# A change to a kernel

A Trainium2 kernel in raw Bass. Each change is traced through the code before it is run; then its result is given, and at the end why.

## The inputs

From the reference program:

~~~python
D_MODEL = 1024
BATCH = 1
SEQ = 512
DEPTH = 1
GRID_W = 64
CTX_LEN = 256
N_DIR = 2
N_MOD = 6
NORM_EPS = 1e-6
RWKV_HEAD = 64
RWKV_HEADS = 8
D_RWKV = RWKV_HEADS * RWKV_HEAD
LORA_W = 64
LORA_A = 64
LORA_G = 128
RWKV_COLS = 3 * D_RWKV + LORA_W + LORA_A + LORA_G
GN_EPS = 64e-5
MLSTM_HEADS = 4
MLSTM_DQK = 64
MLSTM_DV = 128
D_MLSTM_QK = MLSTM_HEADS * MLSTM_DQK
D_MLSTM = MLSTM_HEADS * MLSTM_DV
MLSTM_CHUNK = 64
IN_SIZES = (RWKV_COLS, 2 * D_MLSTM_QK, D_MLSTM, N_DIR * MLSTM_HEADS, N_DIR * MLSTM_HEADS, D_MLSTM, D_MODEL, D_MODEL)
IN_COLS = RWKV_COLS + 2 * D_MLSTM_QK + 2 * D_MLSTM + 2 * N_DIR * MLSTM_HEADS + 2 * D_MODEL
PEER_HEADS = 8
N_KEYS = 128
N_EXPERTS = N_KEYS * N_KEYS
PEER_TOPK = 16
PEER_QDIM = 256
KEY_DIM = PEER_QDIM // 2
PEER_BLOCK = 128
kernel_name = "hybrid_rwkv7_mlstm_peer_dit_layer"
~~~

The reference program's inputs, by name, type and shape:

~~~text
x: float32 [1, 512, 1024]
c: float32 [1, 1024]
ctx: float32 [1, 256, 1024]
c_ctx: float32 [1024]
ada_w: float32 [1, 1024, 6144]
ada_b: float32 [1, 6144]
norm1_g: float32 [1, 1024]
w_in: float32 [1, 1024, 5392]
rwkv_conv: float32 [1, 3, 1792]
rwkv_w0: float32 [1, 2, 512]
rwkv_w_up: float32 [1, 2, 64, 512]
rwkv_a0: float32 [1, 2, 512]
rwkv_a_up: float32 [1, 2, 64, 512]
rwkv_g_up: float32 [1, 128, 512]
rwkv_k_k: float32 [1, 512]
rwkv_k_a: float32 [1, 512]
rwkv_r_k: float32 [1, 512]
rwkv_ln_w: float32 [1, 512]
rwkv_ln_b: float32 [1, 512]
mlstm_conv: float32 [1, 3, 512]
mlstm_i_b: float32 [1, 2, 4]
mlstm_f_b: float32 [1, 2, 4]
mlstm_norm_g: float32 [1, 512]
w_branch_a: float32 [1, 512, 1024]
w_branch_b: float32 [1, 512, 1024]
w_out: float32 [1, 1024, 1024]
norm2_g: float32 [1, 1024]
peer_wq: float32 [1, 1024, 2048]
peer_keys: float32 [1, 8, 2, 128, 128]
peer_u: float32 [1, 16384, 1024]
peer_v: float32 [1, 16384, 1024]
final_g: float32 [1024]
~~~

## The kernel

This version passes the check below. Parts that the changes do not touch are left out, as marked.

~~~python
from contextlib import ExitStack
import numpy as np
import concourse.bass as bass
from concourse import mybir
F32 = mybir.dt.float32
F32R = mybir.dt.float32r
U32 = mybir.dt.uint32
ALU = mybir.AluOpType
ACT = mybir.ActivationFunctionType
AX = mybir.AxisListType
P = 128
D = 1024
KT = D // P
# ... lines 14 to 16 left out
N_MOD = 6
# ... lines 18 to 20 left out
RW_TILES = 14
# ... lines 22 to 25 left out
MH = 4
DQK, DV = 64, 128
MC = 128
GROWS = 36
QK_TILES = 4
PH, NK, TOPK = 8, 128, 16
class Count:
    def __init__(self, eng, sem):
        self.eng, self.sem, self.n = eng, sem, 0
    def __call__(self, ins):
        ins.then_inc(self.sem, 1)
        self.n += 1
        self.eng.wait_ge(self.sem, self.n)
class Steps:
    def __init__(self, sem, names):
        self.sem, self.names = sem, list(names)
    def start(self, eng):
        eng.sem_inc(self.sem, 1)
    def wait(self, eng, i, name):
        eng.wait_ge(self.sem, i * len(self.names) + (self.names.index(name) + 2))
    def wait_last(self, eng, i):
        eng.wait_ge(self.sem, i * len(self.names) + 1)
    def mark(self, ins):
        ins.then_inc(self.sem, 1)
def product(pe, out, wh, wl, xh, xl, first, last):
    pe.matmul(out, wh, xh, start=first, stop=False)
    pe.matmul(out, wl, xh, start=False, stop=False)
    return pe.matmul(out, wh, xl, start=False, stop=last)
class Buffers:
    def __init__(self):
        self.used = []
    def semaphore(self, nc, name):
        s = nc.alloc_semaphore(name)
        self.used.append(s)
        return s
    def clear_semaphores(self, nc):
        nc.clear_and_free_semaphores(self.used)
        self.used = []
        nc.all_engine_barrier()
def alloc(nc, ctx, side="left"):
    def sb(name, shape, dt=F32):
        return ctx.enter_context(nc.sbuf_tensor(name, shape, dt, side=side))
    return sb
MOD_W = 512
MOD_TILES = N_MOD * D // MOD_W
MOD_FIRST = 2 * D // MOD_W
PER = MOD_W // P
LAG = 3
# ... lines 74 to 80 stand in the diff
            return b.semaphore(nc, name)
        def psum(name, shape):
            return ctx.enter_context(nc.psum_tensor(name, shape, F32))
        cc = sb("cc", [P, KT, 2])
        th = sb("cc_th", [P, KT, 2])
        g1 = sb("g1", [P, KT])
        bias = sb("ada_bias", [P, N_MOD * KT])
        scale = sb("scale1", [P, 2, KT])
        raw = sb("mod_raw", [P, PER, 2])
        raw2 = sb("mod_raw2", [P, LATE])
        silu_x = sb("silu_x", [P, D])
        ring = sb("win_ring", [P, 2, KT, P])
        wh, wl = sb("win_hi", [P, 2, KT, P], F32R), sb("win_lo", [P, 2, KT, P], F32R)
        cw = sb("conv_r", [P, RW_TILES, 3])
        cq = sb("conv_q", [P, QK_TILES, 3])
        h, xx, xc = b.h, b.acc, b.fC[:, 0:KT, :]
        ada = (b.fX[:, 0:KT, :], h[:, :, 0:MOD_W])
        flat_q = b.qX[:].rearrange("p a t -> p (a t)")
        rs = flat_q[:, D:D + TX + TC]
        ada_rows = [b.fX[:, KT + 2 * r:KT + 2 * r + 2, :].rearrange("p a t -> p (a t)") for r in range(3)]
        ada_rows.append(flat_q[:, 0:D])
        silu_c = b.qC[:].rearrange("p a t -> p (a t)")
        junk = h[:, 0:D // TC, TX:]
        row = b.fC[0:2, KT:KT + 6, :].rearrange("p (n a) t -> p n (a t)", a=2)
        flat_v = b.vM[:].rearrange("p n h v -> p (n h v)")
        sq = flat_v[:, 0:4 * (TX + TC)].rearrange("p (s n t) -> p s n t", s=2, n=2)
        late = flat_v[:, 0:2 * D].rearrange("p (s d) -> p s d", s=2)
        ps_x = psum("ps_px", [P, 2, TX])
        ps_c = [psum(f"ps_pc{k}", [P, 512]) for k in range(2)]
        ps_row = [psum(f"ps_row{k}", [P, MOD_W]) for k in range(2)]
        ps_b = psum("ps_bc", [P, 2, 512])
        ps_mod = ps_c[1]
        small_in, x_in, h_out, const_in, conv_in = sem("fr_small"), sem("fr_x"), sem("fr_h_out"), sem("fr_const"), sem("fr_conv")
        ada_in = [sem(f"fr_ada{k}") for k in range(2)]
        row_in = [sem(f"fr_row{k}") for k in range(PER)]
        tanh_done, silu_done, bc_mm, bc_out = sem("fr_tanh"), sem("fr_silu"), sem("fr_bc_mm"), sem("fr_bc_out")
        sq_done, paired, sum_mm, root_done = sem("fr_sq"), sem("fr_paired"), sem("fr_sum"), sem("fr_root")
        ada_mm, row_out, turned_mm = sem("fr_ada_mm"), sem("fr_row_out"), sem("fr_turned")
        scaled, h_hi, h_lo, h_done = sem("fr_scaled"), sem("fr_h_hi"), sem("fr_h_lo"), sem("fr_h_done")
        dve = sem("fr_dve")
        ring_in = [sem(f"proj_in{k}") for k in range(2)]
        mm_done = [sem(f"proj_mm{k}") for k in range(2)]
        centre = [sem(f"proj_centre{k}") for k in range(2)]
        taps = [sem(f"proj_taps{k}") for k in range(2)]
        w_hi = [sem(f"proj_w_hi{k}") for k in range(2)]
        w_lo = [sem(f"proj_w_lo{k}") for k in range(2)]
        one, col_done = sem("proj_vec"), sem("proj_col")
        late_in = [sem(f"mod2_in{k}") for k in range(2)]
        late_done = sem("mod2_done")
# ... lines 130 to 136 stand in the diff
            sp.dma_start(b.ident[:], a["ident"]).then_inc(small_in, 16)
            sp.dma_start(g1[:], a["norm1_g"]).then_inc(small_in, 16)
            sp.dma_start(bias[:], a["ada_b"]).then_inc(small_in, 16)
            sp.dma_start(ada[0], a["ada_w"][ORDER[0]]).then_inc(ada_in[0], 16)
            sp.dma_start(xx[:], a["xT"]).then_inc(x_in, 16)
            sp.dma_start(xc, a["ctxT"]).then_inc(x_in, 16)
            sp.dma_start(ada[1], a["ada_w"][ORDER[1]]).then_inc(ada_in[1], 16)
            for k in range(2):
                sp.dma_start(ring[:, k], a["w_rw"][k]).then_inc(ring_in[k], 16)
            sp.wait_ge(ada_mm, 1)
            sp.dma_start(ada[0], a["ada_w"][ORDER[2]]).then_inc(ada_in[0], 16)
            for r in range(PER):
                sp.dma_start(ada_rows[r], a["ada_rows"][r]).then_inc(row_in[r], 16)
            sp.dma_start(cw[:], a["rwkv_conv"]).then_inc(conv_in, 16)
            sp.dma_start(cq[:], a["mlstm_conv"]).then_inc(conv_in, 16)
            sp.dma_start(b.masks[:], a["rwkv_masks"]).then_inc(const_in, 16)
            sp.dma_start(b.unit[:], a["unit"]).then_inc(const_in, 16)
            sp.dma_start(b.block_ones[:], a["block_ones"]).then_inc(const_in, 16)
            sp.dma_start(b.w_gates[:], a["w_gates"]).then_inc(const_in, 16)
            sp.dma_start(b.wa_up[:], a["wa_up"]).then_inc(const_in, 16)
            sp.dma_start(b.rw_vecs[:], a["rw_vecs"]).then_inc(const_in, 16)
            sp.dma_start(b.rwo_vecs[:], a["rwo_vecs"]).then_inc(const_in, 16)
            def late_row(n):
                if n >= 2:
                    sp.wait_ge(late_done, n - 1)
                sp.dma_start(late[:, n % 2], a["ada_rows"][PER + n]).then_inc(late_in[n % 2], 16)
            for k in range(2):
                sp.wait_ge(w_lo[k], 1)
                sp.dma_start(ring[:, k], a["w_rw"][2 + k]).then_inc(ring_in[k], 16)
            sp.wait_ge(root_done, 3)
            for n in range(2):
                late_row(n)
            for j in range(0, KT, 2):
                sp.wait_ge(h_done, j + 2)
                sp.dma_start(h_dram[:, j:j + 2], xx[:, j:j + 2]).then_inc(h_out, 16)
            for t in range(4, RW_TILES + QK_TILES):
                sp.wait_ge(w_lo[t % 2], t // 2)
                sp.dma_start(ring[:, t % 2], a["w_rw"][t]).then_inc(ring_in[t % 2], 16)
                for n in range(2 * t - 6, 2 * t - 4):
                    late_row(n)
            for n in range(2 * (RW_TILES + QK_TILES) - 6, LATE):
                late_row(n)
            sp.wait_ge(h_out, 16 * (KT // 2))
            sp.wait_ge(const_in, 112)
        @block.gpsimd
        def _(g):
            def rest(i, k):
                g.wait_ge(w_hi[k], i + 1)
                g.tensor_tensor(wl[:, k], ring[:, k], wh[:, k], ALU.subtract).then_inc(w_lo[k], 1)
            def column_order(j):
                g.wait_ge(h_done, j + 1)
                g.tensor_copy(h[:, j, 0:TX].rearrange("p (w r) -> p w r", r=ROWS),
                              xx[:, j].rearrange("p (r w) -> p w r", w=GRID_W)).then_inc(col_done, 1)
# ... lines 190 to 198 left out
        def _(act):
# ... lines 200 to 217 left out
            act.activation(rs[:, 0:TX], ps_x[:, 0], ACT.Ln, bias=b.eps[:, 0:1], scale=1.0 / D).then_inc(root_done, 1)
            act.activation(rs[:, TX:], ps_c[0][:, 0:TC], ACT.Ln, bias=b.eps[:, 0:1], scale=1.0 / D).then_inc(root_done, 1)
# ... lines 220 to 227 left out
            def high(j):
                act.wait_ge(scaled, 2 * j + 2)
                for s, (lo, hi) in enumerate(halves):
                    m = act.activation(b.hh[:, j, lo:hi], value(j)[s], ACT.Identity, bias=b.mod[:, j, s:s + 1])
                m.then_inc(h_hi, 1)
            def whole(j):
                act.wait_ge(h_lo, j + 1)
                for s in range(2):
                    m = act.activation(value(j)[s], value(j)[s], ACT.Identity, bias=b.mod[:, j, s:s + 1])
                m.then_inc(h_done, 1)
# ... lines 238 to 244 left out
            for k in range(2):
                act.sem_inc(taps[k], 1)
            with act.Fori(0, n_r) as i:
                for k in range(2):
                    act.wait_ge(mm_done[k], i + 1)
# ... lines 250 to 255 left out
            for i in range(n_q):
                for k in range(2):
                    act.wait_ge(mm_done[k], n_r + i + 1)
# ... lines 259 to 266 left out
        def _(pe):
# ... lines 268 to 292 left out
            for n, t in enumerate(ORDER):
                for q in range(PER):
                    o = 2 * (t * PER + q)
# ... lines 296 to 304 left out
            for j in range(KT + LAG):
                if j < KT:
                    pe.wait_ge(h_lo, j + 1)
                    mm = channel(0, j)
                    if j == KT - 1:
                        mm.then_inc(mm_done[0], 1)
# ... lines 311 to 314 left out
            mm.then_inc(mm_done[1], 1)
            with pe.Fori(1, n_r + n_q) as i:
                for k in range(2):
                    pe.wait_ge(w_lo[k], i + 1)
                    pe.wait_ge(taps[k], i + 1)
# ... lines 320 to 323 left out
                    mm.then_inc(mm_done[k], 1)
        @block.vector
        def _(v):
# ... lines 327 to 339 left out
            for r in range(PER):
# ... lines 341 to 345 left out
            lo, hi = R_TILE * PER, (R_TILE + 1) * PER
            v.tensor_tensor(b.mod[:, lo:hi, :], raw[:], bias[:, lo:hi].unsqueeze(2).to_broadcast([P, PER, 2]), ALU.add)
            v.wait_ge(turned_mm, 1)
            link(v.tensor_tensor(b.mod[:, 0:lo, :], ps_mod[:, 0:2 * lo].rearrange("p (g s) -> p g s", s=2),
                                 bias[:, 0:lo].unsqueeze(2).to_broadcast([P, lo, 2]), ALU.add))
            for s in range(2):
                m = v.scalar_tensor_tensor(out=scale[:, s], in0=b.mod[:, KT:2 * KT, s], scalar=1.0, in1=g1[:],
# ... lines 353 to 360 left out
            def low(j):
                v.wait_ge(h_hi, j + 1)
                for s, (lo, hi) in enumerate(halves):
                    m = v.scalar_tensor_tensor(out=b.hl[:, j, lo:hi], in0=h[:, j, TX:] if s else xx[:, j],
                                               scalar=b.mod[:, j, s:s + 1], in1=b.hh[:, j, lo:hi],
                                               op0=ALU.add, op1=ALU.subtract)
                m.then_inc(h_lo, 1)
            scale_by(0)
            for j in range(KT):
                if j + 1 < KT:
                    scale_by(j + 1)
                low(j)
            def late_rows(t):
                for n in range(2 * t, min(2 * t + 2, LATE)):
                    v.wait_ge(late_in[n % 2], (n // 2 + 1) * 16)
                    v.scalar_tensor_tensor(out=late[:, n % 2], in0=late[:, n % 2], scalar=1.0, in1=silu_x[:], op0=ALU.mult,
                                           op1=ALU.mult, accum_out=raw2[:, n:n + 1]).then_inc(late_done, 1)
            for i in range(n_r):
                for k in range(2):
                    v.wait_ge(centre[k], i * 2 + 2)
                    t = i * 2 + k
                    z = ps_x[:, k].rearrange("p (r w) -> p r w", w=GRID_W)
                    o = b.fX[:, t, :].rearrange("p (r w) -> p r w", w=GRID_W)
                    zc, oc = ps_c[k][:, 0:TC], b.fC[:, t, :]
                    v.scalar_tensor_tensor(out=o[:, :, 1:], in0=z[:, :, :-1], scalar=cw[:, t, 0:1],
                                           in1=o[:, :, 1:], op0=ALU.mult, op1=ALU.add)
                    v.scalar_tensor_tensor(out=oc[:, 1:], in0=zc[:, :-1], scalar=cw[:, t, 0:1],
                                           in1=oc[:, 1:], op0=ALU.mult, op1=ALU.add).then_inc(one, 1)
                    v.wait_ge(one, i * 2 + k + 1)
                    v.scalar_tensor_tensor(out=o[:, :, :-1], in0=z[:, :, 1:], scalar=cw[:, t, 2:3],
                                           in1=o[:, :, :-1], op0=ALU.mult, op1=ALU.add)
                    v.scalar_tensor_tensor(out=oc[:, :-1], in0=zc[:, 1:], scalar=cw[:, t, 2:3],
                                           in1=oc[:, :-1], op0=ALU.mult, op1=ALU.add).then_inc(taps[k], 1)
                    late_rows(t)
            for i in range(n_q):
                for k in range(2):
                    v.wait_ge(centre[k], 2 * (n_r + i) + 2)
                    t = 2 * i + k
                    z = ps_x[:, k].rearrange("p (r w) -> p r w", w=GRID_W)
                    o = b.qX[:, t, :].rearrange("p (w r) -> p r w", r=ROWS)
                    zc, oc = ps_c[k][:, 0:TC], b.qC[:, t, :]
                    v.scalar_tensor_tensor(out=o[:, 1:, :], in0=z[:, :-1, :], scalar=cq[:, t, 0:1],
                                           in1=o[:, 1:, :], op0=ALU.mult, op1=ALU.add)
                    v.scalar_tensor_tensor(out=oc[:, 1:], in0=zc[:, :-1], scalar=cq[:, t, 0:1],
                                           in1=oc[:, 1:], op0=ALU.mult, op1=ALU.add).then_inc(one, 1)
                    v.wait_ge(one, RW_TILES + t + 1)
                    v.scalar_tensor_tensor(out=o[:, :-1, :], in0=z[:, 1:, :], scalar=cq[:, t, 2:3],
                                           in1=o[:, :-1, :], op0=ALU.mult, op1=ALU.add)
                    v.scalar_tensor_tensor(out=oc[:, :-1], in0=zc[:, 1:], scalar=cq[:, t, 2:3],
# ... lines 410 to 416 stand in the diff
N_MASKS = 4 + len(LEVELS)
def rwkv_masks():
    r = np.arange(C)
    out = np.zeros((C, 2, N_MASKS, C), np.float32)
    for z in range(2):
        first = (lambda s, t: s < t) if z == 0 else (lambda s, t: s > t)
        s_t = first(r[:, None], r[None, :])
        t_s = s_t.T
        def off(size):
            same = (r[:, None] // (2 * size)) == (r[None, :] // (2 * size))
            return same & ((r[:, None] // size) != (r[None, :] // size))
        out[:, z, M_NEG1_ST] = -0.5 * (off(1) & s_t).astype(np.float32)
        out[:, z, M_STRICT] = s_t
        out[:, z, M_NEG_INCL] = -0.5 * (s_t | np.eye(C, dtype=bool)).astype(np.float32)
        out[:, z, M_INCL] = s_t | np.eye(C, dtype=bool)
        for n, size in enumerate(LEVELS):
            out[:, z, M_OFF + n] = 0.5 * (off(size) & t_s)
    return np.concatenate([out, out], 0)
def phase_rwkv_features(nc, a, b, f, T, tag):
    nch = T // C
    with ExitStack() as ctx:
        sb = alloc(nc, ctx)
        def sem(name):
            return b.semaphore(nc, name + tag)
        wa_up, vecs = b.wa_up, b.rw_vecs
        half = sb("rw_half" + tag, [P, 4, PAIRS])
        ka = sb("rw_ka" + tag, [P, 2, PAIRS])
        w65 = sb("w65" + tag, [P, PAIRS, nch, C + 1])
        first = sb("w65_first" + tag, [P, nch, C + 1])
        tmp = sb("rw_tmp" + tag, [P, PAIRS, T])
        th = sb("rw_th" + tag, [P, 2, T])
        ps = [ctx.enter_context(nc.psum_tensor(f"ps_rf{k}" + tag, [P, 512], F32)) for k in range(4)]
        ps_n = [ctx.enter_context(nc.psum_tensor(f"ps_rn{k}" + tag, [P, 512], F32)) for k in range(PAIRS)]
        tanh_wd, half_done, proj = sem("rwf_tanh"), sem("rwf_half"), sem("rwf_proj")
        th_done, dec_done, a_done = sem("rwf_th"), sem("rwf_decay"), sem("rwf_a")
        sq_in, sq_done, norm_mm, norm_max, norm_root = (sem("rwf_kk"), sem("rwf_sq"), sem("rwf_norm"),
                                                        sem("rwf_max"), sem("rwf_sqrt"))
        dve, scanned, slot_done, normed = sem("rwf_dve"), sem("rwf_scanned"), sem("rwf_slot"), sem("rwf_normed")
        line_pool, line_act = sem("rwf_line_pool"), sem("rwf_line_act")
        block = ctx.enter_context(nc.Block())
        units = [(z, c) for z in range(2) for c in range(PAIRS)]
        @block.scalar
        def _(act):
            act.activation(f[0:64, 12, :], f[0:64, 12, :], ACT.Tanh).then_inc(tanh_wd, 1)
            for c in range(PAIRS):
                act.wait_ge(sq_in, c + 1)
                act.activation(tmp[:, c, :], b.kk[:, c, 0:T], ACT.Square).then_inc(sq_done, 1)
            act.wait_ge(half_done, 1)
            for n, (z, c) in enumerate(units):
                act.wait_ge(proj, n + 1)
                act.activation(th[:, n % 2], ps[2 * (n % 2)][:, 0:T], ACT.Tanh, bias=half[:, z, c:c + 1],
                               scale=0.5).then_inc(th_done, 1)
                act.activation(b.qa[:, z, c, 0:T], ps[2 * (n % 2) + 1][:, 0:T], ACT.Tanh,
                               bias=half[:, 2 + z, c:c + 1], scale=0.5).then_inc(a_done, 1)
# ... lines 471 to 473 left out
                act.activation(w65[:, c, :, 1:] if z == 0 else w65[:, c, :, 0:C],
                               th[:, n % 2].rearrange("p (n t) -> p n t", t=C), ACT.Exp,
                               bias=b.eps[:, 2:3], scale=-HALF_DECAY).then_inc(dec_done, 1)
                if z == 1:
                    act.wait_ge(a_done, n + 1)
                    act.activation(b.ke[:, z, c, 0:T], b.qa[:, z, c, 0:T], ACT.Identity, bias=ka[:, 1, c:c + 1],
# ... lines 480 to 561 left out
def phase_rwkv_scan(nc, a, b, f, T, tag, need_out):
    nch = T // C
    with ExitStack() as ctx:
        sb = alloc(nc, ctx)
        def sem(name):
            return b.semaphore(nc, name + tag)
# ... lines 568 to 577 left out
        psw = [[ctx.enter_context(nc.psum_tensor(f"ps_rs{g}{k}" + tag, [P, 2, 512], F32)) for k in range(2)]
# ... lines 579 to 596 left out
        block = ctx.enter_context(nc.Block())
# ... lines 598 to 883 left out
def phase_rwkv_output(nc, a, b, h_dram, mg, block):
    f = b.fX
    with ExitStack() as ctx:
        sb = alloc(nc, ctx)
        def sem(name):
            return b.semaphore(nc, name)
# ... lines 890 to 894 left out
        ps = [ctx.enter_context(nc.psum_tensor(f"ps_ro{k}", [P, TX], F32)) for k in range(8)]
# ... lines 896 to 903 left out
        def _(sp):
            mg.load(sp, 0, 0)
            for k in range(2):
                sp.dma_start(mg.h[:, 4 * k:4 * k + 4], h_dram[:, 4 * k:4 * k + 4]).then_inc(h_in[k], 16)
# ... lines 908 to 921 left out
        def _(act):
# ... lines 923 to 931 left out
            for n, (z, c) in enumerate(units):
                act.wait_ge(var_mm, n + 1)
                act.activation(sq[:, z, c], ps[n][:], ACT.Ln, bias=b.eps[:, 1:2], scale=1.0 / C).then_inc(rooted, 1)
# ... lines 935 to 967 left out
                                 j == 0, j == KT - 1)
                mm.then_inc(mg.w_mm, 1)
            o_tile(0)
            pe.wait_ge(vec_in, 16)
            pe.wait_ge(gd_done, 1)
            pe.wait_ge(rooted, len(units))
            for c in range(PAIRS):
                mm = pe.matmul(ps[4 + c][:], g_up[:, c * P:(c + 1) * P], gd[:], start=True, stop=True)
            mm.then_inc(gate_mm, 1)
            for n in range(1, O_TILES):
                o_tile(n)
        @block.vector
        def _(v):
            link = Count(v, dve)
            for c in range(PAIRS):
                m = v.tensor_scalar(bonus[:, c], b.ke[:, 0, c], vecs[:, 0, c:c + 1], None, ALU.mult)
            m.then_inc(bonus_in, 1)
            for n, (z, c) in enumerate(units):
                v.wait_ge(mean_mm, n + 1)
                v.scalar_tensor_tensor(out=b.rwo[:, z, c], in0=ps[n % 4][:], scalar=-1.0 / C, in1=b.rwo[:, z, c],
                                       op0=ALU.mult, op1=ALU.add).then_inc(centred, 1)
            v.wait_ge(tanh_done, 1)
            v.tensor_scalar(gd[:], gd[:], 0.5, 0.5, ALU.mult, ALU.add).then_inc(gd_done, 1)
            v.wait_ge(gate_mm, 1)
            for c in range(PAIRS):
                m = v.tensor_tensor(bonus[:, c], ps[4 + c][:], f[:, 8 + c, :], ALU.mult)
            m.then_inc(evac, 1)
            link(v.tensor_scalar(vecs[:, 2, :], vecs[:, 2, :], 2.0, None, ALU.mult))
            for n, (z, c) in enumerate(units):
                v.wait_ge(inverse, n + 1)
                m = v.tensor_tensor(sq[:, z, c], sq[:, z, c], b.rwo[:, z, c], ALU.mult)
            link(m)
            link(v.tensor_tensor(b.ya[:], sq[:, 0], sq[:, 1], ALU.add))
            for c in range(PAIRS):
                m = v.tensor_scalar(b.ya[:, c], b.ya[:, c], vecs[:, 1, c:c + 1], vecs[:, 2, c:c + 1], ALU.mult, ALU.add)
            link(m)
            v.wait_ge(evac, 1)
            link(v.tensor_tensor(b.ya[:], b.ya[:], bonus[:], ALU.add))
            v.wait_ge(gate_mm, 2)
            for c in range(PAIRS):
                m = v.tensor_tensor(b.ya[:, c], ps[4 + c][:], b.ya[:, c], ALU.mult)
            m.then_inc(mg.ya_done, 1)
            v.wait_ge(mg.ya_done, 1)
NEG_M, INTER, FLOOR = 0, 1, 2
COL_C, COL_W, COL_INTER, COL_FLOOR = 0, 1, 2, 3
F_ROW = 64
LN_MAX = 85.0
# ... lines 1015 to 1021 stand in the diff
        sb = alloc(nc, ctx)
        def sem(name):
            return b.semaphore(nc, name)
        wv, wg = b.win_v, b.w_gates
        th = sb("qk_tanh", [P, QK_TILES, TX])
        sg = sb("gate_scan", [GROWS, 2, T])
        bias = sb("gate_bias", [GROWS, 2])
        resets = sb("gate_resets", [GROWS, 2, NCH, MC])
        bsum = sb("gate_b", [GROWS, T])
        m = sb("gate_m", [GROWS, T])
        mp = sb("gate_mprev", [GROWS, NCH])
        c2 = sb("gate_c2", [GROWS, T])
# ... lines 1034 to 1055 stand in the diff
            sp.dma_start(b.select[:], a["select"]).then_inc(next_in, 16)
            sp.dma_start(b.m_mask[:], a["m_mask"]).then_inc(next_in, 16)
            sp.dma_start(b.mlstm_g[:], a["mlstm_g"]).then_inc(next_in, 16)
# ... lines 1059 to 1064 stand in the diff
                mm = pe.matmul(ps_c[0:F_ROW + GROWS, 0:TC], wg[:, j, :], b.h[:, j, TX:],
                               start=(j == 0), stop=(j == KT - 1))
            mm.then_inc(g_mm, 1)
            pe.wait_ge(v_in, 16)
            for n, t in enumerate(order):
                if n >= 2:
                    pe.wait_ge(v_out, n - 1)
                for j in range(KT):
                    mm = pe.matmul(ps_v[n % 2][:], b.h[:, j, t * MC:(t + 1) * MC], wv[:, j, :], start=(j == 0), stop=(j == KT - 1))
                mm.then_inc(v_mm, 1)
            pe.wait_ge(rows_done, 1)
            for n in range(NCH):
                for k in range(4):
                    o = (n * 2 + k % 2) * GROWS
                    tr = pe.transpose(ps_t[k // 2][:, o:o + GROWS], turn[:, k, n * MC:(n + 1) * MC], ident[:])
# ... lines 1080 to 1085 stand in the diff
            act.wait_ge(want[0], 1)
            act.activation(bsum[:], f, ACT.Abs).then_inc(act_done, 1)
            act.wait_ge(act_done, 1)
            act.activation(bsum[:], bsum[:], ACT.Exp, scale=-1.0).then_inc(act_done, 1)
            act.wait_ge(act_done, 2)
            act.activation(bsum[:], bsum[:], ACT.Ln, bias=1.0).then_inc(act_done, 1)
            act.wait_ge(ones_col, 1)
            def evict(n):
                act.wait_ge(v_mm, n + 1)
                act.activation(b.vM[:, order[n], :, 0:DV], ps_v[n % 2][:].rearrange("p (h v) -> p h v", v=DV),
                               ACT.Copy).then_inc(v_out, 1)
            for n in range(2):
                evict(n)
            act.wait_ge(want[1], 1)
            act.activation(rows[:, 4], rows[:, 4], ACT.Exp).then_inc(act_done, 1)
            act.activation(rows[:, INTER], rows[:, INTER], ACT.Exp).then_inc(act_done, 1)
            act.activation(rows[:, FLOOR], rows[:, FLOOR], ACT.Exp, scale=-1.0).then_inc(act_done, 1)
            for n in range(2, len(order)):
# ... lines 1104 to 1109 stand in the diff
            for s, (z, n) in enumerate(((b.qX, TX), (b.qC, TC))):
                v.wait_ge(tanh_done, s + 1)
                zf, tf = z[:], th[:, :, 0:n]
                link(v.scalar_tensor_tensor(out=zf, in0=tf, scalar=1.0, in1=zf, op0=ALU.add, op1=ALU.mult))
                link(v.tensor_scalar(z[:, 0:half], z[:, 0:half], 0.5, None, ALU.mult))
                link(v.tensor_scalar(z[:, half:], z[:, half:], 0.5 * DQK ** -0.5, None, ALU.mult))
            v.wait_ge(small_in, 48)
            v.wait_ge(g_mm, 1)
            for k, name in ((1, want[0]), (0, dve)):
                for lo, hi, rev in ((0, 32, False), (32, GROWS, True)):
                    for dst, src in (((0, TC), ps_c[:, 0:TC]), ((TC, T), ps_x[:])):
                        s = src[F_ROW * k + lo:F_ROW * k + hi, :]
                        m_ = v.tensor_scalar(sg[lo:hi, k, dst[0]:dst[1]], s[:, ::-1] if rev else s,
                                             bias[lo:hi, k:k + 1], None, ALU.add)
                if k:
                    m_.then_inc(want[0], 1)
                else:
                    link(m_)
            v.wait_ge(act_done, 3)
            link(v.scalar_tensor_tensor(out=f, in0=f, scalar=0.0, in1=bsum[:], op0=ALU.min, op1=ALU.subtract))
            link(v.tensor_tensor_scan(out=m[:], data0=f, data1=ig, initial=0.0, op0=ALU.add, op1=ALU.max))
            link(v.tensor_tensor_scan(out=bsum[:], data0=resets[:, 0].rearrange("p n t -> p (n t)"), data1=f,
                                      initial=0.0, op0=ALU.mult, op1=ALU.add))
            link(v.tensor_tensor(rows[:, 3], ig, bsum[:], ALU.subtract))
            link(v.memset(mp[:, 0:1], 0.0))
            link(v.tensor_copy(mp[:, 1:], m[:, MC - 1:T - 1:MC]))
            link(v.tensor_copy(c2[:], rows[:, 3]))
            link(v.tensor_tensor(c2[:, 0:T:MC], c2[:, 0:T:MC], mp[:], ALU.max))
            link(v.tensor_tensor_scan(out=rows[:, NEG_M], data0=resets[:, 1].rearrange("p n t -> p (n t)"),
                                      data1=c2[:], initial=0.0, op0=ALU.add, op1=ALU.max))
            big = [GROWS, NCH, MC]
            def chunks(ap):
                return ap.rearrange("p (n t) -> p n t", t=MC)
            link(v.tensor_tensor(chunks(rows[:, INTER]), mp[:].unsqueeze(2).to_broadcast(big),
                                 chunks(rows[:, NEG_M]), ALU.subtract))
            link(v.tensor_tensor(chunks(rows[:, 4]), chunks(rows[:, 3]),
                                 chunks(rows[:, NEG_M])[:, :, MC - 1:MC].to_broadcast(big), ALU.subtract))
            link(v.tensor_scalar(rows[:, FLOOR], m[:], -LN_MAX, None, ALU.max))
            v.tensor_scalar(rows[:, NEG_M], rows[:, NEG_M], -1.0, None, ALU.mult).then_inc(want[1], 1)
            v.wait_ge(want[1], 1)
            def in_time(dst, src, lo, hi):
                if lo == 0:
                    return v.tensor_copy(dst[lo:hi, :], src[lo:hi, :])
                v.tensor_copy(dst[lo:hi, 0:TC], src[lo:hi, 0:TC][:, ::-1]).then_inc(row_copy, 1)
                return v.tensor_copy(dst[lo:hi, TC:T], src[lo:hi, TC:T][:, ::-1])
            for k, kind, ready in ((COL_C, 3, 3), (COL_W, 4, 4), (COL_INTER, INTER, 5), (COL_FLOOR, FLOOR, 6)):
                v.wait_ge(act_done, ready)
                for lo, hi in ((0, 32), (32, GROWS)):
# ... lines 1158 to 1163 left out
            for k in range(2):
                v.tensor_copy(b.g_cols[:, k].rearrange("p n k r -> p (n k r)"),
                              ps_t[k][:, 0:NCH * 2 * GROWS]).then_inc(cols_done, 1)
def phase_mlstm(nc, a, b):
# ... lines 1168 to 1175 left out
    with ExitStack() as ctx:
        sb = alloc(nc, ctx)
        def sem(name):
            return b.semaphore(nc, name)
# ... lines 1180 to 1195 left out
        ps_s = [ctx.enter_context(nc.psum_tensor(f"ps_ms{k}", [P, 512], F32)) for k in range(2)]
        ps_e = [ctx.enter_context(nc.psum_tensor(f"ps_me{k}", [P, 512], F32)) for k in range(2)]
        ps_u = [ctx.enter_context(nc.psum_tensor(f"ps_mu{k}", [P, 512], F32)) for k in range(2)]
        ps_i = [ctx.enter_context(nc.psum_tensor(f"ps_mi{k}", [P, 512], F32)) for k in range(2)]
# ... lines 1200 to 1208 left out
        block = ctx.enter_context(nc.Block())
# ... lines 1210 to 1338 left out
        def _(act):
            def exponents(h):
                for z in range(2):
                    n = 2 * h + z
                    act.wait_ge(e_mm, n + 1)
                    for i in range(n_x):
                        t = slice(i * MC, (i + 1) * MC)
                        act.activation(pw[:, z, h, t], ps_e[(n + 1) % 2][:, t], ACT.Exp,
                                       bias=cols(COL_C, n_c + i, z, slice(h, h + 1))).then_inc(exp_done, 1)
# ... lines 1348 to 1379 left out
            act.activation(ssq[:], ssq[:], ACT.Ln, bias=b.eps[:, 0:1], scale=1.0 / DV).then_inc(rooted, 1)
# ... lines 1381 to 1487 left out
def phase_merge(nc, a, b, mg, first, block):
    with ExitStack() as ctx:
        sb = alloc(nc, ctx)
        def sem(name):
            return b.semaphore(nc, name)
# ... lines 1493 to 1500 left out
        ps = [ctx.enter_context(nc.psum_tensor(f"ps_mg{k}", [P, TX], F32)) for k in range(8)]
# ... lines 1502 to 1590 left out
        def _(act):
# ... lines 1592 to 1618 left out
            act.activation(rs[:], ps[1][:], ACT.Ln, bias=b.eps[:, 0:1], scale=1.0 / D).then_inc(rooted, 1)
            act.wait_ge(rooted, 1)
            act.activation(rs[:], rs[:], ACT.Exp, scale=-0.5).then_inc(rooted, 1)
            for j in range(KT):
                act.wait_ge(scaled, j + 1)
                act.activation(b.h2h[:, j], h2[:, j], ACT.Identity, bias=b.mod[:, 3 * KT + j, 0:1]).then_inc(h2_hi, 1)
# ... lines 1625 to 1628 left out
        def _(v):
# ... lines 1630 to 1643 left out
            link(v.tensor_scalar(gt[:], b.mod[:, 2 * KT:3 * KT, 0], 0.5, None, ALU.mult))
# ... lines 1645 to 1671 left out
            link(v.scalar_tensor_tensor(out=g2[:], in0=b.mod[:, 4 * KT:5 * KT, 0], scalar=1.0, in1=g2[:],
                                        op0=ALU.add, op1=ALU.mult))
            v.wait_ge(rooted, 2)
            def low(j):
                v.wait_ge(h2_hi, j + 1)
                v.scalar_tensor_tensor(out=b.h2l[:, j], in0=h2[:, j], scalar=b.mod[:, 3 * KT + j, 0:1], in1=b.h2h[:, j],
# ... lines 1678 to 1686 left out
class Hidden:
    AHEAD = 4
    def __init__(self, nc, ctx, a, b, a_dram):
# ... lines 1690 to 1694 left out
        self.ps = [ctx.enter_context(nc.psum_tensor(f"ps_a{k}", [P, TX], F32)) for k in range(2)]
# ... lines 1696 to 1699 left out
    def load(self, sp, t, q, first=False):
# ... lines 1701 to 1727 left out
def phase_route(nc, a, b, hidden, first, block):
    with ExitStack() as ctx:
        sb = alloc(nc, ctx)
        def sem(name):
            return b.semaphore(nc, name)
# ... lines 1733 to 1735 left out
        S = b.acc[:, 4:8].rearrange("p (h k) (t n) -> p h k t n", h=2, n=NK)
# ... lines 1737 to 1753 left out
        ps_q = [ctx.enter_context(nc.psum_tensor(f"ps_q{k}", [P, TX], F32)) for k in range(2)]
        ps_s = [ctx.enter_context(nc.psum_tensor(f"ps_sc{k}", [P, TT, NK], F32)) for k in range(2)]
# ... lines 1756 to 2037 left out
def phase_weights(nc, a, b, hidden, w_dram, block):
    SUB = 4
    S = 4
# ... lines 2041 to 2043 left out
    with ExitStack() as ctx:
        sb = alloc(nc, ctx)
        def sem(name):
            return b.semaphore(nc, name)
# ... lines 2048 to 2053 left out
        ps = [ctx.enter_context(nc.psum_tensor(f"ps_w{k}", [P, SUB, NK], F32)) for k in range(S)]
# ... lines 2055 to 2061 left out
        def bodies(eng, body, after=None):
# ... lines 2063 to 2137 left out
        def _(act):
            def measure(t, s):
                act.activation(away[:, s], iota, ACT.Abs, bias=b.slots[:, 3, bass.ds(t, 1)]).then_inc(dist, 1)
            def build(t, s, turn_):
                act.wait_ge(dist, turn_ * S + (s + 1))
                act.activation(oi[:, s, SUB - 2], away[:, s], ACT.Relu, bias=b.slots[:, 2, bass.ds(t, 1)],
# ... lines 2144 to 2162 left out
def phase_experts(nc, a, b, hidden, w_dram, out, block):
# ... lines 2164 to 2166 left out
    with ExitStack() as ctx:
        sb = alloc(nc, ctx)
        def sem(name):
            return b.semaphore(nc, name)
# ... lines 2171 to 2178 left out
        ps_y = [ctx.enter_context(nc.psum_tensor(f"ps_y{k}", [P, TX], F32)) for k in range(KT - 2)] + hidden.ps
# ... lines 2180 to 2229 left out
        def _(act):
# ... lines 2231 to 2254 left out
            act.activation(rs[:], ps_y[0][:], ACT.Ln, bias=b.eps[:, 0:1], scale=1.0 / D).then_inc(rooted, 1)
# ... lines 2256 to 2269 left out
        def _(v):
# ... lines 2271 to 2281 left out
            for j in range(KT):
                v.wait_ge(y_done, j + 1)
                v.scalar_tensor_tensor(out=b.x1[:, j], in0=ps_y[j][:], scalar=b.mod[:, 5 * KT + j, 0:1],
# ... lines 2285 to 2321 left out
            pe.matmul(ps_y[0][:], b.ones[:], sq[:, 0], start=True, stop=False)
            pe.wait_ge(squared, KT)
            mm = pe.matmul(ps_y[0][:], b.ones[:], sq[:, KT - 1], start=False, stop=True)
            mm.then_inc(summed, 1)
def build_program(nc, a, out):
    with ExitStack() as ctx:
        sb = alloc(nc, ctx)
        b = Buffers()
        b.ones = sb("ones", [P, P])
        b.eps = sb("eps", [P, 4])
        b.ident = sb("ident", [P, P])
        b.mod = sb("mod", [P, N_MOD * KT, 2])
        b.silu_c = sb("silu_c", [P, KT, 2])
        b.acc = sb("mixed", [P, KT, TX])
        b.ya, b.yb = b.acc[:, 0:PAIRS], b.acc[:, PAIRS:]
        mixers = ExitStack()
        b.masks = alloc(nc, mixers)("rwkv_masks", [P, 2, N_MASKS, C])
        b.unit = alloc(nc, mixers)("unit", [P, C])
        b.block_ones = alloc(nc, mixers)("block_ones", [P, P])
        const = ctx.enter_context(nc.semaphore("const_done"))
        with nc.Block() as block:
            @block.gpsimd
            def _(g):
                g.memset(b.ones[:], 1.0).then_inc(const, 1)
                g.memset(b.eps[:, 0:1], NORM_EPS).then_inc(const, 1)
                g.memset(b.eps[:, 1:2], GN_EPS).then_inc(const, 1)
                g.memset(b.eps[:, 2:3], -HALF_DECAY).then_inc(const, 1)
                g.wait_ge(const, 4)
        h_dram = nc.dram_tensor("h_scratch", [P, KT, TX], F32, kind="Internal").ap()
        with mixers:
            sm = alloc(nc, mixers)
            b.fX = sm("fX", [P, RW_TILES, TX])
            spent = ExitStack()
            b.fC = alloc(nc, spent, "right")("fC", [P, RW_TILES, TC])
            b.wa_up = sm("wa_up", [P, 2, D_RWKV])
            b.rw_vecs = sm("rw_vecs", [P, 6, PAIRS])
            b.rwo_vecs = sm("rwo_vecs", [P, 3, PAIRS])
            with ExitStack() as ml:
                sl = alloc(nc, ml)
                b.qX = sl("qX", [P, QK_TILES, TX])
                b.qC = sl("qC", [P, QK_TILES, TC])
                b.vM = sl("vM", [P, (TX + TC) // MC, MH, DV + 1])
                b.ends = sl("gate_ends", [GROWS, (TX + TC) // MC])
                b.neg_m = sl("gate_neg_m", [GROWS, TX])
                b.g_cols = sl("g_cols", [P, 2, (TX + TC) // MC, 2, GROWS])
                with ExitStack() as norm:
                    b.h = alloc(nc, norm)("h_f32", [P, KT, TX + TC])
                    b.w_gates = alloc(nc, norm)("win_gates", [P, KT, F_ROW + GROWS])
# ... lines 2370 to 2382 stand in the diff
                sr, gone = alloc(nc, rw), alloc(nc, spent, "right")
                b.ke = sr("ke", [P, 2, PAIRS, TX])
                b.kk = gone("kk", [P, PAIRS, TX])
                b.qa = gone("qa", [P, 2, PAIRS, TX])
                b.G = gone("G", [P, 2, PAIRS, TX // C * (C + 1)])
                b.state = gone("rw_state", [P, 2, PAIRS, C])
                phase_rwkv_features(nc, a, b, b.fC, TC, "_c")
                phase_rwkv_scan(nc, a, b, b.fC, TC, "_c", False)
                phase_rwkv_features(nc, a, b, b.fX, TX, "_x")
                b.rwo = sr("rwo", [P, 2, PAIRS, TX])
                phase_rwkv_scan(nc, a, b, b.fX, TX, "_x", True)
                spent.close()
                b.clear_semaphores(nc)
                late = alloc(nc, ctx, "right")
                b.h2h = late("h2_hi", [P, KT, TX], F32R)
                b.h2l = late("h2_lo", [P, KT, TX], F32R)
                merging = ExitStack()
                mg = MergeWeights(nc, merging, a, b)
                merge_block = ExitStack()
                block = merge_block.enter_context(nc.Block())
                phase_rwkv_output(nc, a, b, h_dram, mg, block)
        w_dram = nc.dram_tensor("w_scratch", [W_BLOCKS, P, NK, W_TOKENS], F32, kind="Internal").ap()
        a_dram = nc.dram_tensor("a_scratch", [NK, P, TX], F32, kind="Internal").ap()
        b.x1 = sb("x1", [P, KT, TX])
        first = FirstQuery(nc, ctx, b)
        with merging:
            with merge_block:
                phase_merge(nc, a, b, mg, first, block)
        hidden = Hidden(nc, ctx, a, b, a_dram)
        with ExitStack() as route:
            st = alloc(nc, route)
            b.slots = st("slots", [P, 5, TX + 16])
            joined = ExitStack()
            block = joined.enter_context(nc.Block())
            phase_route(nc, a, b, hidden, first, block)
            phase_weights(nc, a, b, hidden, w_dram, block)
        with joined:
            phase_experts(nc, a, b, hidden, w_dram, out, block)
def column(v):
    return v.reshape(-1, P).T
def weight_tiles(w):
    k, n = w.shape
    return w.reshape(k // P, P, n // P, P).transpose(2, 1, 0, 3)
def turned(x):
    return x.T.reshape(-1, P, x.shape[0]).transpose(1, 0, 2)
def laid_out(x, c, ctx, c_ctx, ada_w, ada_b, norm1_g, w_in, rwkv_conv, rwkv_w0, rwkv_w_up, rwkv_a0,
             rwkv_a_up, rwkv_g_up, rwkv_k_k, rwkv_k_a, rwkv_r_k, rwkv_ln_w, rwkv_ln_b, mlstm_conv,
             mlstm_i_b, mlstm_f_b, mlstm_norm_g, w_branch_a, w_branch_b, w_out, norm2_g, peer_wq,
             peer_keys, peer_u, peer_v, final_g):
    rw_cols = RW_TILES * P
# ... lines 2433 to 2436 left out
    for k, (w, bias) in enumerate(((w_i, mlstm_i_b[0]), (w_f, mlstm_f_b[0]))):
        for z in range(2):
            gates[:, F_ROW * k + 32 * z:F_ROW * k + 32 * z + MH] = w[:, z * MH:(z + 1) * MH]
            gate_bias[32 * z:32 * z + MH, k] = bias[z]
# ... lines 2441 to 2453 left out
    return {
        "xT": turned(x[0]), "ctxT": turned(ctx[0]),
        "cc": np.stack([c[0], c_ctx], -1).reshape(KT, P, 2).transpose(1, 0, 2),
        "ada_w": ada_w[0][:, :R_TILE * MOD_W].reshape(KT, P, R_TILE, MOD_W).transpose(2, 1, 0, 3), "ada_b": column(ada_b[0]),
        "ada_rows": ada_w[0][:, R_TILE * MOD_W:].T.reshape(PER + LATE, P, D), "norm1_g": column(norm1_g[0]),
# ... lines 2459 to 2461 left out
        "rwkv_conv": rwkv_conv[0].reshape(3, RW_TILES, P).transpose(2, 1, 0),
        "mlstm_conv": mlstm_conv[0].reshape(3, QK_TILES, P).transpose(2, 1, 0),
# ... lines 2464 to 2494 left out
~~~

## The check

Each version is built for the chip and then run in the instruction-level simulator with its race detector on. The run must end, and the outputs must be finite and agree with the reference within bounds. A version can fail by a data race, a semaphore race, a deadlock, NaN or inf, wrong values, a read of memory that it has not written, or a refusal by the build. The simulator fills memory that was never written with NaN and refuses most reads of bytes that still belong to an earlier tile.

## Change 1, to the kernel above

~~~diff
--- before.py
+++ after.py
@@ -74,7 +74,7 @@
 LATE = (MOD_TILES - MOD_FIRST) * PER
 ORDER = (0, 2, 1)
 R_TILE = 3
-def phase_front(nc, a, b, h_dram):
+def phase_front(nc, a, b, h_dram, block):
     with ExitStack() as ctx:
         sb = alloc(nc, ctx)
         def sem(name):
@@ -130,7 +130,8 @@
         n_r, n_q = RW_TILES // 2, QK_TILES // 2
         pairs = KT // 2
         halves = ((0, TX), (TX, TX + TC))
-        block = ctx.enter_context(nc.Block())
+        b.front_end = sem("fr_end")
+        b.front_mm, b.front_taps, b.front_h, b.front_col, b.front_const = mm_done, taps, h_done, col_done, const_in
         @block.sync
         def _(sp):
             sp.dma_start(cc[:], a["cc"]).then_inc(small_in, 16)
@@ -410,7 +411,7 @@
                                            in1=oc[:, :-1], op0=ALU.mult, op1=ALU.add).then_inc(taps[k], 1)
                     late_rows(RW_TILES + t)
             v.wait_ge(late_done, LATE)
-            v.tensor_tensor(b.mod[:, R_TILE * PER + PER:, 0], raw2[:], bias[:, R_TILE * PER + PER:], ALU.add).then_inc(dve, 1)
+            v.tensor_tensor(b.mod[:, R_TILE * PER + PER:, 0], raw2[:], bias[:, R_TILE * PER + PER:], ALU.add).then_inc(b.front_end, 1)
 HALF_DECAY = 0.5 * DECAY
 LEVELS = [2, 4, 8, 16, 32]
 M_NEG1_ST, M_STRICT, M_NEG_INCL, M_INCL, M_OFF = 0, 1, 2, 3, 4
@@ -1015,7 +1016,7 @@
 UNITS = 2 * MH
 V_ORDER = [(TX + n * MC) // MC for n in range(TC // MC)] + list(range(TX // MC))
 V_LATE = 2
-def phase_values(nc, a, b):
+def phase_values(nc, a, b, block):
     T = TX + TC
     NCH = T // MC
     with ExitStack() as ctx:
@@ -1034,22 +1035,25 @@
         rows = sb("gate_rows", [GROWS, 5, T])
         turn = sb("gate_turn", [GROWS, 4, T])
         ident = sb("gate_ident", [GROWS, GROWS])
+        ps_t = [ctx.enter_context(nc.psum_tensor(f"ps_gt{k}", [P, 512], F32)) for k in range(2)]
+        ps_v = [ctx.enter_context(nc.psum_tensor(f"ps_pv{k}", [P, 512], F32)) for k in range(2)]
         ps_x = ctx.enter_context(nc.psum_tensor("ps_gx", [P, TX], F32))
         ps_c = ctx.enter_context(nc.psum_tensor("ps_gc", [P, 512], F32))
-        ps_v = [ctx.enter_context(nc.psum_tensor(f"ps_pv{k}", [P, 512], F32)) for k in range(2)]
-        ps_t = [ctx.enter_context(nc.psum_tensor(f"ps_gt{k}", [P, 512], F32)) for k in range(2)]
         v_in, small_in, next_in = sem("val_in"), sem("mlg_in"), sem("mls_in")
         v_mm, v_out, g_mm = sem("val_mm"), sem("val_out"), sem("val_g_mm")
         tanh_done, dve, ones_col = sem("val_tanh"), sem("val_dve"), sem("ones_column")
         act_done, t_done, cols_done = sem("mlg_act"), sem("mlg_t"), sem("mlg_cols")
         want = [sem(f"mlg_want{k}") for k in range(2)]
         rows_done, row_copy = sem("mlg_rows"), sem("mlg_row_copy")
-        block = ctx.enter_context(nc.Block())
+        tiles = (RW_TILES + QK_TILES) // 2
         f, ig = sg[:, 1, :], sg[:, 0, :]
         order = V_ORDER[:len(V_ORDER) - V_LATE]
         @block.sync
         def _(sp):
+            for k in range(2):
+                sp.wait_ge(b.front_mm[k], tiles)
             sp.dma_start(wv[:], a["w_mv"]).then_inc(v_in, 16)
+            sp.wait_ge(b.front_end, 1)
             sp.dma_start(bias[:], a["gate_bias"]).then_inc(small_in, 16)
             sp.dma_start(resets[:], a["gate_resets"]).then_inc(small_in, 16)
             sp.dma_start(ident[:], a["ident"][0:GROWS, 0:GROWS]).then_inc(small_in, 16)
@@ -1059,6 +1063,9 @@
             sp.wait_ge(next_in, 48)
         @block.tensor
         def _(pe):
+            pe.wait_ge(b.front_const, 112)
+            pe.wait_ge(b.front_h, KT)
+            pe.wait_ge(b.front_col, KT)
             for j in range(KT):
                 pe.matmul(ps_x[0:F_ROW + GROWS, :], wg[:, j, :], b.h[:, j, 0:TX], start=(j == 0), stop=(j == KT - 1))
             for j in range(KT):
@@ -1080,6 +1087,8 @@
             tr.then_inc(t_done, 1)
         @block.scalar
         def _(act):
+            for k in range(2):
+                act.wait_ge(b.front_taps[k], tiles + 1)
             act.activation(th[:], b.qX[:], ACT.Tanh, scale=0.5).then_inc(tanh_done, 1)
             act.wait_ge(dve, 3)
             act.activation(th[:, :, 0:TC], b.qC[:], ACT.Tanh, scale=0.5).then_inc(tanh_done, 1)
@@ -1104,6 +1113,7 @@
                 evict(n)
         @block.vector
         def _(v):
+            v.wait_ge(b.front_end, 1)
             v.memset(b.vM[:, :, :, DV:], 1.0).then_inc(ones_col, 1)
             link = Count(v, dve)
             half = QK_TILES // 2
@@ -2370,13 +2380,16 @@
                     with ExitStack() as parts:
                         sp_ = alloc(nc, parts)
                         b.hh, b.hl = sp_("h_hi", [P, KT, TX + TC], F32R), sp_("h_lo", [P, KT, TX + TC], F32R)
-                        phase_front(nc, a, b, h_dram)
+                        front_block = ExitStack()
+                        block = front_block.enter_context(nc.Block())
+                        phase_front(nc, a, b, h_dram, block)
                     later = alloc(nc, ml, "right")
                     b.select = later("select", [GROWS, UNITS, P])
                     b.m_mask = later("m_mask", [P, 2, MC])
                     b.mlstm_g = later("mlstm_g", [P, MH])
                     b.win_v = later("win_v", [P, KT, MH * DV])
-                    phase_values(nc, a, b)
+                    with front_block:
+                        phase_values(nc, a, b, block)
                     phase_mlstm(nc, a, b)
             b.clear_semaphores(nc)
             with ExitStack() as rw:
~~~

### Trace

1. The hunks, in order.
 - `phase_front` takes `block` instead of entering its own `nc.Block()`. It creates `fr_end` and publishes `mm_done`, `taps`, `h_done`, `col_done` and `const_in` on `b`.
 - The last vector instruction of the front (`b.mod[...]` from `raw2` and `bias`) now increments `b.front_end` rather than `dve`.
 - `phase_values` takes `block`, moves `ps_t` and `ps_v` ahead of `ps_x` and `ps_c`, and drops its own block.
 - `phase_values` gains waits: sync on `front_mm` and then `front_end`; tensor on `front_const`, `front_h` and `front_col`; scalar on `front_taps`; vector on `front_end`.
 - `build_program` opens `front_block` outside `phase_front` and closes it after `phase_values`.
 The separation that the end of the front's block gave is gone, so only these waits, and the front's own waits that stand earlier in the same engine's queue, order values after front. SBUF and PSUM of the front are still released at Python level when its `with` ends, so values receive the same bytes and banks.

2. Semaphore totals.
 - `mm_done[k]`: one increment before the loop (`mm.then_inc(mm_done[0], 1)` and `mm.then_inc(mm_done[1], 1)`), then one per trip of `pe.Fori(1, n_r + n_q)`. With n_r = 7 and n_q = 2 the trips are 1 to 8, so the total is 9. `tiles = (14 + 4) // 2 = 9`, which agrees.
 - `taps[k]`: `act.sem_inc(taps[k], 1)` gives 1, then 7 + 2 increments give 10. `tiles + 1 = 10` agrees.
 - `const_in`: seven DMAs of 16, total 112, agrees.
 - `h_done` and `col_done`: the printed `high`/`whole` and `column_order` give one per j, with KT = 8.
 - `front_end`: 1.
 All the waits are reachable. Nothing in the front waits on values, so no cycle appears.

3. The removed increment of `dve` by the final add: does a wait depend on it? It was the last vector instruction of the front and no wait follows it there. The values phase makes its own `dve` from `val_dve`. Closed.

4. Scalar engine. `act.activation(th[:], b.qX[:], ACT.Tanh...)` reads `qX`, whose last writer is the vector tap increment on `taps[k]`. The wait for 10 on both k covers it. `th` lands where `hh` was. The readers of `hh` are the tensor matmuls, and tile 8's taps follow `centre`, which follows `mm_done` 9. The write is ordered.

5. Vector engine. `v.wait_ge(b.front_end, 1)` precedes the `ones_col` memset into `vM`. The `late` rows live in `flat_v`, that is, in `vM`; `v.wait_ge(late_done, LATE)` precedes the add that raises `front_end`. Scalar's `evict` writes `vM` after `ones_col`. `bias`, `resets` and `ident` are loaded after `front_end`. These hold.

6. PSUM, by bank. The front takes all eight in order: `ps_x [P, 2, TX]` with TX = 512 fills banks 0 and 1, `ps_c[0]` bank 2, `ps_c[1]` bank 3, `ps_row` 4 and 5, `ps_b` 6 and 7. No other PSUM tensor is open in the printed `build_program`. With the same in-order allocation, values take `ps_t` 0 and 1, `ps_v[0]` bank 2, `ps_v[1]` bank 3, gate `ps_x` bank 4, gate `ps_c` bank 5. Whatever the placement, eight banks were full, so each new tile covers a front tile.

7. Gate matmuls into banks 4 and 5. The earlier users were the modulation rows. The values tensor stream waits `front_h` 8, and `h` is scaled by values that follow from those rows. The exact readers of `ps_row` are left out, so nothing is claimed beyond that.

8. `ps_t` in banks 0 and 1 over front `ps_x`. The transposes follow `pe.wait_ge(rows_done, 1)`, and `rows_done` comes out of the vector/scalar row work, which follows `front_end`, which is behind every tap in the vector queue. Ordered.

9. `ps_v` in banks 2 and 3 over front `ps_c`. Who reads `ps_c[k]` last? For i = 1 of the n_q loop the vector waits `centre[k]` for 2·(7 + 1) + 2 = 18, then `zc = ps_c[k][:, 0:TC]` is the `in0` of two `scalar_tensor_tensor` instructions, the second incrementing `taps[k]` to 10. Scalar's centre step reads the same pair before them (its lines are partly left out).
 What must the tensor engine have seen before `pe.matmul(ps_v[n % 2][:], ...)` at n = 0? In its own queue the last front wait is trip i = 8, `pe.wait_ge(taps[k], 9)`, which covers the tile before the last only. Then come `front_const` 112, `front_h` 8, `front_col` 8, sixteen gate matmuls, and `pe.wait_ge(v_in, 16)`. At n = 0 and n = 1 the guard `if n >= 2` gives no `v_out` wait.

10. Does `v_in` bring the ordering? The sync engine waits `b.front_mm[k]` for 9 and starts `sp.dma_start(wv[:], a["w_mv"])`; `sp.wait_ge(b.front_end, 1)` comes after that start. `mm_done` 9 says that the last convolution matmul has finished writing `ps_x[:, k]` and `ps_c[k]`; it says nothing about their readers. The front's earlier sync waits are `h_out` and `const_in`, also not taps. So no path runs from the last tap's read to `v_in`.
 The tensor engine waits neither `front_taps` nor `front_end`. The DMA of 2 MiB takes several microseconds, so the reads may well be over by then, but duration is no order. The Trainium skill's PSUM page says that TensorE writes against VectorE or ScalarE reads in one bank × quadrant need a semaphore, and all four quadrants are used by both sides here.

11. The same for k = 1: `ps_v[1]` at n = 1 against tile 3's reads of `ps_c[1]`. At n = 2 the wait `v_out` 1 does follow scalar's wait on taps 10, but too late for the first two tiles. The exposure stands at n = 0 and n = 1.

12. `wv` bytes. `win_v` comes from the right, 16 KiB, and can lie over the tail of the front's left allocations (`wh`, `wl`, perhaps `cw` and `cq`). `wh` and `wl` are finished at `mm_done` 9. If it reaches `cq`, the last taps' scalars would be overwritten without order too; exact sizes hinge on left-out constants, so this stays open. The `select` and `m_mask` loads come after `front_end`.

13. Weighing. Counts, SBUF hand-overs and `ps_t` look ordered. The first `ps_v` matmuls write the banks of the front's `ps_c` with no order after the last tile's reads of them, whatever the timing. A race detector that follows semaphores should report it; the only way past is a detector that sees just overlaps in time. The forecast is a data race on PSUM.

Verdict before the run: it fails with a data race (chance of passing: 20 in 100).

### Result

The version failed with a data race.

~~~text
RaceCondition: Single-core race (core 0)
WRITE(win_v) without proper synchronization with prior op READ(conv_q) which is Activation instruction #99, but this WRITE is only synchronized with Activation instructions through #97. The current op is SDMA packets on HWDGE queue of SP (qSPDynamicHW) engines 0,1,2,3,4,5,6,7,8,9,10,11,12,13,14,15 (#76 on engine 0).
Prior Instruction I-401 : ACT Activation out=[dt.float32@qC_set+512:[[1024, 128], [1, 256]]] in=[dt.float32@ps_pc0_set:[[512, 128], [1, 256]], 0, dt.float32@conv_q_set+7:[[12, 128], [1, 1]], 0] func=ActivationFunctionType.Copy  update:S[proj_centre0]++1
Current Instruction I-961 :  SP DMACopy wait:S[proj_mm1]>=9 out=[dt.float32@win_v_set:[[4096, 128], [1, 4096]]] in=[dt.float32@in_w_mv_set:[[4096, 128], [1, 4096]]] queue=qSPDynamicHW mode=Copy oob_is_err=True cce_op=AluOpType.bypass single_packet=False ant_dge_precooked=True  update:S[val_in]+=16
~~~

## Trying a fix

Step 12 left this overlap open, and the message settles it: `win_v` covers `conv_q`. Activation #99 reads `conv_q+7`, centre tap of tile 2, which `mm_done` 9 precedes; the DMA's order reaches Activation #97 only. The sync stream must therefore wait for `front_taps` 10, as step 10's unordered readers also require.

~~~diff
--- before.py
+++ after.py
@@ -1052,5 +1052,5 @@
         def _(sp):
             for k in range(2):
-                sp.wait_ge(b.front_mm[k], tiles)
+                sp.wait_ge(b.front_taps[k], tiles + 1)
             sp.dma_start(wv[:], a["w_mv"]).then_inc(v_in, 16)
             sp.wait_ge(b.front_end, 1)
~~~

Count 10 on both `taps` follows the last reads of `conv_q` by vector, and through `centre` those by scalar and the last matmuls. `v_in` then carries the same order to the first two `ps_v` matmuls. The count is the one scalar already waits for, so no deadlock is expected, and no space changes. The remaining risk is another hand-over hidden behind this race, such as the gate matmuls' banks, whose front readers are left out. Chance of passing: 87 in 100.

The patched version passed the check.

The run confirms the cause: with sync behind 10 on both `front_taps`, the race is gone; the patched version was not run on a chip. It cures the fault, and the load gives up its overlap with the taps of the last two tiles. `front_mm` is now published for no printed reader. "must therefore wait" is too strong: `front_end`, awaited before the load, would also do. No run tested the `ps_v` order alone.

## Why change 1 failed

The deciding rule is in the code and the message: a DMA may overwrite bytes that an engine's compute instructions read only when waits, direct or through other engines, an explicit drain, a barrier or the end of a block order it after every such read. Before the change, the end of the front's own block stood between the two. A chip can be harmed (not run): the Trainium skill's DMA page says that DMA engines do not wait on semaphores and that any wait happens on the issuing sequencer before dispatch. Sync's wait was met too early, so a late tap could read weights as convolution scalars.

The trace in hindsight. The verdict was right, but by another pair: step 13 puts it on `ps_v` over `ps_c`, while the message names `win_v` over `conv_q`. Step 10 held the root: `mm_done` 9 "says nothing about their readers". Step 12 named `cq` and left it open, resting on left-out constants; the result settles that overlap.

Step 13's "SBUF hand-overs" that "look ordered" is false: in the failing version the `wv` load is unordered with the reads of `conv_q`.

Step 4's "The readers of `hh` are the tensor matmuls" is false: `low` reads it too, `in1=b.hh[:, j, lo:hi]`.

The PSUM fault of steps 9 to 11 was not reported, and it rests on the placement in step 6. The patched version lacks it: tensor's `pe.wait_ge(v_in, 16)` now stands behind taps 10. Steps 6, 7 and 8 lean on placement or left-out lines. Step 10's "The front's earlier sync waits are `h_out` and `const_in`" is false as a list: sync also waits on `ada_mm`, `w_lo`, `root_done`, `h_done` and `late_done`, though none of these stands behind the last tile's taps.

To carry over. When two phases are joined into one block and their buffers share bytes, order each write to the shared bytes after the last use of the old bytes on every engine; completion of the matmuls that feed those readers is too early.
